# A change to a kernel

A Trainium2 kernel in raw Bass. Each change is traced through the code before it is run; then its result is given, and at the end why.

## The inputs

From the reference program:

~~~python
D_MODEL = 1024
BATCH = 1
SEQ = 256
DEPTH = 2
N_A_LAYERS = DEPTH // 2
N_B_LAYERS = DEPTH - N_A_LAYERS
D_FF = 2816
A_HEADS = 8
A_KEY_DIM = 128
A_VAL_DIM = D_MODEL // A_HEADS
A_FORGET_DIM = A_HEADS * A_KEY_DIM
A_VAL_WIDTH = A_HEADS * A_VAL_DIM
A_IN_WIDTH = 2 * A_FORGET_DIM + 2 * A_VAL_WIDTH
A_CHUNK = 64
B_WINDOWS = (128, 512, 2048)
B_DILATIONS = (1, 4, 16)
B_GROUPS = 3
B_HEADS = 16
B_HEAD_DIM = D_MODEL // B_HEADS
B_QKV_WIDTH = B_GROUPS * B_HEADS * B_HEAD_DIM
B_BLOCK = 128
NUM_BUCKETS = 32
MAX_DISTANCE = 2048
EPS = 1e-6
N_A_LAYERS_2 = DEPTH // 2
N_B_LAYERS_2 = DEPTH - N_A_LAYERS_2
HEAD_DIM = 64
SB_HEADS = D_MODEL // HEAD_DIM
SWA_Q_HEADS = D_MODEL // HEAD_DIM
SWA_KV_HEADS = 4
SWA_GROUP = SWA_Q_HEADS // SWA_KV_HEADS
WINDOW = 128
Q_BLOCK = 128
ROPE_THETA = 10000.0
RMS_EPS = 1e-6
FFN_RES_SCALE = 0.5
_drawn_inputs = setup_inputs
def setup_inputs(seed=0):
    out = dict(first_inputs(seed))
    for name, value in second_inputs(seed + 1).items():
        if name != "x":
            out[name + "_2"] = value
    return out
def setup_inputs(seed=0):
    import zlib
    import numpy as np
    out = dict(_drawn_inputs(seed))
    spreads = {}
    factors = {'k_gain': 3.381,
     'b_q_gain': 3.607,
     'ffn1_norm_2': 6.31,
     'mix_norm_2': 4.928,
     'ffn2_norm_2': 7.312,
     'kv_norm_2': 8.0,
     'swa_sinks_2': 166.074,
     'final_norm_2': 23.987}
    for name, (base, spread) in spreads.items():
        noise = np.random.default_rng([zlib.crc32(name.encode()), seed]).standard_normal(out[name].shape)
        drawn = base * np.exp(spread * noise) if base else spread * noise
        out[name] = __import__('jax').numpy.asarray(drawn.astype(out[name].dtype))
    for name, factor in factors.items():
        out[name] = (out[name] * factor).astype(out[name].dtype)
    return out
~~~

## The kernel

This version passes the check below. Parts that the changes do not touch are left out, as marked.

~~~python
import math
from contextlib import ExitStack
import numpy as np
import concourse.bass as bass
from concourse import mybir
ALU = mybir.AluOpType
ACT = mybir.ActivationFunctionType
AX = mybir.AxisListType
F32 = mybir.dt.float32
F32R = mybir.dt.float32r
I32 = mybir.dt.int32
P = 128
T = 256
D = 1024
# ... lines 15 to 19 left out
NPAIR = KC // 2
# ... lines 21 to 25 left out
HEADS = 16
HD = 64
GROUPS = 3
# ... lines 29 to 33 left out
CLASSES = 4
OF_CLASS = T // CLASSES
SHIFTS = 2 * CLASSES - 1
BIAS_AT = ((0, SHIFTS * P), (SHIFTS * P, P), (SHIFTS * P + P, P))
BIAS_COLS = (SHIFTS + 2) * P
BIAS_PRODUCTS = (((0, 0, 2 * T),), ((0, 2 * T, SHIFTS * P),), ((1, SHIFTS * P, (SHIFTS + 1) * P), (2, (SHIFTS + 1) * P, BIAS_COLS)))
A_HEADS = 8
LEVELS = 8
HALF_BLOCK = P // 2
# ... lines 43 to 83 left out
    for half in range(2):
# ... lines 85 to 94 left out
    half = HD // 2
# ... lines 96 to 100 left out
    for (w, dil), (first, cols) in zip(zip(WINDOWS, DILATIONS), BIAS_AT):
# ... lines 102 to 108 left out
def build_program(nc, io, upto=None):
    ctx = ExitStack()
    def sb(name, shape, dt=F32, stack=ctx):
        return stack.enter_context(nc.sbuf_tensor(name, shape, dt))
    def sem(name):
        return ctx.enter_context(nc.semaphore(name))
# ... lines 115 to 119 left out
    def stage(name, kind, count, per_fill=1):
        assert len(kinds) % 2 == 0 and fills[0] % 2 == 0
        stages[name] = {"base": len(kinds), "count": count, "kind": kind, "fill": fills[0]}
        kinds.extend([kind] * count)
        fills[0] += count // per_fill
    for layer in layers:
# ... lines 126 to 130 left out
        if layer == "dil":
            stage("dil", "k8", 3 * GROUPS * HEADS // 4)
        if layer == "stick":
            stage("stick", "k8", 3 * HEADS // 4)
        if layer == "swa_kv":
            stage("swa_kv", "k8", 2)
        if layer == "swa":
            stage("swa", "k8", HEADS // 4)
# ... lines 139 to 141 left out
    rows = 0
    for name, n in (("norm_gain", 6 * KC), ("kv_norm", KC), ("ffn1_norm_2", 2 * KC), ("mix_norm_2", 2 * KC),
                    ("ffn2_norm_2", 2 * KC), ("kv_norm_2", KC), ("final_norm_2", KC)):
        GAIN[name] = rows
        rows += n
    GAIN_ROWS = rows
# ... lines 148 to 165 left out
    update_of = {name: e for e, (name, _) in enumerate(updates)}
# ... lines 167 to 175 left out
    whi = sb("whi", [P, 2, SLOT], F32R)
    wlo = sb("wlo", [P, 2, SLOT], F32R)
    shift = sb("shift", [P, 8])
    x = sb("x", [P, KC, T])
# ... lines 180 to 190 stand in the diff
    rbx8 = sb("rbx8", [BUCKETS + 1, GROUPS * P], F32, spare)
    onehot = sb("onehot", [BUCKETS + 1, BIAS_COLS], F32, spare)
    rows_late = sb("rows_late", [P, P], F32, spare)
    aux_in = sb("aux_in", [P, P], F32, spare)
# ... lines 195 to 205 left out
    AUX = 2 * A_HEADS + 1 + 2 * GROUPS
    aux = sb("aux", [P, AUX])
    q_gain = sb("q_gain", [P, GROUPS])
# ... lines 209 to 213 left out
    sinks = sb("sinks", [P, HEADS])
# ... lines 215 to 245 left out
    region.close()
    init = ExitStack()
    x_in = sb("x_in", [P, T // P, D], F32, init)
# ... lines 249 to 255 stand in the diff
    OUT_TURNED = (0, 1, 2, 7)
    BANK_LAST = 3
    BANK_SUM = 2
# ... lines 259 to 279 left out
    bias_in, bias_masked, bias_made, bias_copied, bias_stored = [sem(n) for n in ("bias_in", "bias_masked", "bias_made", "bias_copied", "bias_stored")]
# ... lines 281 to 329 left out
    def by_class(ap):
        return ap.rearrange("p (c i k) -> p c k i", c=2, k=CLASSES)
    def classes(ap):
        return ap.rearrange("p (c k i) -> p c k i", c=2, k=CLASSES)
    def ordered(ap, e, which):
# ... lines 335 to 337 left out
        return ap.rearrange("p (k i) -> p i k", k=CLASSES) if by_classes else ap.rearrange("p (i k) -> p i k", k=CLASSES)
    def class_tokens(ap, tile):
        return ap.rearrange("p (i a r) -> p a r i", a=2, r=2)[:, tile, :, :]
    def r_of(e):
        return r[:, e % 2:e % 2 + 1, :].broadcast_to([P, 2, T])
    def hidden(i, part):
        return hT[:, bass.ds(2 * i, 2), part, :]
    def wide(bank, part):
        return ps[:, bank:bank + 2, T * part:T * (part + 1)]
# ... lines 347 to 352 left out
    before = dict(zip(order[1:], order))
# ... lines 354 to 388 left out
    HG_SLOTS = HG_QFI + HG_UNITS
    HG_TICKS = HG_SLOTS + NPAIR
    HG_SCORES = 3
    HG_OUT = 2
# ... lines 393 to 399 stand in the diff
    HG_PAIRED = 6
    def hg_decays(t):
        heads = [hd for hd in hg_heads(t, 1) if t < HG_PAIRED]
        return heads + [hd for hd in hg_heads(t, 1) + hg_heads(t, 0) if t >= HG_PAIRED and t % 3 == 0]
# ... lines 404 to 424 left out
    HG_OWN = (LEVELS - 1) * P
    HG_CROSS = HG_OWN + T
    DL_TILE = T + P
    region = ExitStack()
    dl_t = sb("dl_t", [P, 2, 2 * T], F32, region)
    dl_q = sb("dl_q", [P, GROUPS, 2 * T], F32, region)
    dl_k = sb("dl_k", [P, 2, GROUPS, 2 * T], F32, region)
    dl_v = sb("dl_v", [P, 2, T // P, 4 * HD], F32, region)
    dl_w = sb("dl_w", [P, 2, CLASSES, 4 * HD], F32, region)
    dl_bias = sb("dl_bias", [P, 2, 2 * DL_TILE], F32, region)
    dl_S = sb("dl_S", [P, 2, 2 * DL_TILE], F32, region)
    dl_PT = sb("dl_PT", [P, 2, 2 * DL_TILE], F32, region)
# ... lines 437 to 449 left out
    dl_bias_in0, dl_bias_in1 = [sem(n) for n in ("dl_bias_in0", "dl_bias_in1")]
# ... lines 451 to 453 left out
    DL_UNIT = 3 * GROUPS
    DL_UNITS = HEADS // 4
    DL_SLOTS = DL_UNIT * DL_UNITS
    DL_TICKS = DL_SLOTS + NPAIR
# ... lines 458 to 468 stand in the diff
        if point == 3:
            return 0
        return point // 2 - 1 if point % 2 == 0 and 2 <= point // 2 < DL_SLOTS else None
    def dl_slot(t):
        return t // DL_UNIT, t % DL_UNIT, t % DL_UNIT >= 2 * GROUPS
    def dl_qk_number(t):
        u, j, _ = dl_slot(t)
        return 2 * GROUPS * u + min(j, 2 * GROUPS)
    def dl_heads(point, steps):
        return [hd for two in dl_due(point, steps) for hd in (2 * two, 2 * two + 1)]
# ... lines 479 to 487 stand in the diff
        if dl_split(hd, tile):
            return ps[:, DL_BANK:DL_BANK + 3, DL_TILE:]
        return ps[:, DL_BANK + 2 * (hd % 2) + 1 - tile, 0:DL_TILE].rearrange("p (b n) -> p b n", b=3)
    def dl_packed(hd):
        return hd >= HEADS - 2
    def dl_all_of(hd):
        return hd - hd % 2 + 2 if dl_packed(hd) else hd + 1
    def dl_turned_out(hd):
        first = 2 * DL_TILE * (hd % 2) if dl_packed(hd) else 0
        bank = DL_BANK if dl_packed(hd) else DL_BANK + 2 * (hd % 2)
        return ps[:, bank:DL_BANK + 4 if first == 0 else DL_BANK + 3, :].rearrange("p b n -> p (b n)")[:, first:first + 2 * DL_TILE]
# ... lines 499 to 519 left out
    SK_UNITS = HEADS // 4
# ... lines 521 to 539 left out
    def rope_of(which):
        return rope[:, which:which + 1, :].broadcast_to([P, 2, T])
# ... lines 542 to 572 left out
    block = ctx.enter_context(nc.Block())
    @block.sync
    def _(sp):
        sp.dma_start(x_in[:, :, :], io["x"].rearrange("b (t p) d -> p (b t) d", p=P)).then_inc(x_arrived, 16)
        def load(n, n2, par, kind, source):
            k = 0
            for half, (_, size, chunks) in enumerate(HALVES[kind]):
                sp.wait_ge(lo_done, 2 * n + half + 1)
                sp.dma_start(raw[:, 2 * par + half, :size].rearrange("p (k w) -> p k w", w=W2),
                             source(k, k + chunks)).then_inc(w_arrived[2 * par + half], 16)
# ... lines 583 to 603 left out
        def rows_of(name, w):
            st = stages[name]
            with sp.Fori(0, NPAIR // 2) as i:
                for j in range(2):
                    n, _, par = at(st, i, j)
                    for half in range(2):
                        sp.wait_ge(lo_done, 2 * n + half + 1)
                        sp.dma_start(raw[:, 2 * par + half, :D], w[bass.ds(4 * P * i + P * (2 * j + half), P), :]).then_inc(w_arrived[2 * par + half], 16)
# ... lines 612 to 643 left out
        for half in range(2):
            cols = slice(D // 2 * half, D // 2 * (half + 1))
            for t in range(T // P):
                sp.wait_ge(final_copied[t], half + 1)
                sp.dma_start(io["out"][0, P * t:P * (t + 1), cols], out_sb[:, t, cols]).then_inc(out_stored, 16)
        sp.wait_ge(out_stored, 2 * 16 * (T // P))
    @block.tensor
    def _(pe):
        pe.sem_inc(slot_done, 2)
        pe.sem_inc(first_half_done, 2)
        def products(n, n2, par, kind, hi, lo, fill, bank, wait_x=None, mid=None):
# ... lines 655 to 674 left out
        def value_products(n, n2, par, kind, hi, lo, fill, bank, mid=None):
# ... lines 676 to 693 left out
        def wide_products(n, n2, par, kind, moving, fill, bank, waits, first=True, last=True, chunk0=0, mid=None):
# ... lines 695 to 733 left out
        def ffn(f):
            st, e = stages[f"up{f}"], reads[f"up{f}"]
            def body(i, waits):
                for j in range(2):
                    sums = waits and j == 1 and norms[f"up{f}"] != norms.get(before.get(f"up{f}"))
# ... lines 739 to 791 left out
        def hgrn():
# ... lines 793 to 796 left out
            def late(t):
# ... lines 798 to 817 left out
                for hd in hg_heads(t, 3):
# ... lines 819 to 824 left out
                    for half in range(2):
                        for level in range(LEVELS - 2):
                            for n in range(2):
                                at0 = P * level + P // 2 * half + HALF_BLOCK // 2 * n
                                block = P * half + HALF_BLOCK * n
                                E = hg_E[:, hd % HG_DEEP, level, block:block + HALF_BLOCK]
                                keys = E if level else hg_k[:, par, first + block:first + block + HALF_BLOCK]
                                nc.tensor.matmul(hg_all[HALF_BLOCK * n:HALF_BLOCK * (n + 1), at0:at0 + HALF_BLOCK // 2], keys, hg_half(E, level, 1),
                                                 start=True, stop=True, tile_position=(0, HALF_BLOCK * n))
                        for n in range(2):
                            at0 = HG_OWN + P * half + HALF_BLOCK * n
# ... lines 836 to 838 left out
                        at0 = P * (LEVELS - 2) + P // 2 * half
                        E = hg_E[:, hd % HG_DEEP, LEVELS - 2, P * half:P * (half + 1)]
# ... lines 841 to 844 left out
            for t in range(HG_TICKS):
# ... lines 846 to 851 left out
                else:
                    if t == HG_SLOTS:
                        pe.wait_ge(hg_oln, sum(start + 5 < HG_SLOTS for start in HG_START))
                        pe.wait_ge(bias_copied, GROUPS)
# ... lines 856 to 865 left out
                if t in HG_BIAS_AT:
                    g = HG_BIAS_AT.index(t)
                    if g:
                        pe.wait_ge(bias_copied, g)
                    else:
                        pe.wait_ge(bias_masked, 2)
                    for group, first, end in BIAS_PRODUCTS[g]:
                        at0 = first - BIAS_PRODUCTS[g][0][1]
                        mm = nc.tensor.matmul(ps[:, HG_BIAS_BANK, at0:at0 + end - first], rbx8[:, P * group:P * (group + 1)], onehot[:, first:end],
                                              start=True, stop=True)
                    mm.then_inc(bias_made, 1)
        def dil():
            st, e, ek = stages["dil"], reads["dil"], reads["dil"] - 1
            def steps(point):
                slot = dl_projected(point)
# ... lines 881 to 890 left out
                for two in dl_due(point, DL_PV):
                    u, c = divmod(two, 2)
                    pe.wait_ge(dl_PTd, 2 * two + 2)
                    pe.wait_ge(evac_done, st["fill"] + DL_UNIT * u + DL_UNIT - 1 + 3)
# ... lines 895 to 901 left out
                    for kind in range(CLASSES):
                        at0 = OF_CLASS * kind
                        for odd in range(2):
                            w = dl_w[:, u % 2, kind, HD * (2 * c + odd):HD * (2 * c + odd + 1)]
                            mm = nc.tensor.matmul(ps[HD * odd:HD * (odd + 1), DL_OUT, T * c + at0:T * c + at0 + OF_CLASS], w,
                                                  dl_PT[:, odd, 2 * T + at0:2 * T + at0 + OF_CLASS], start=False, stop=kind == CLASSES - 1,
                                                  tile_position=(0, HD * odd), skip_group_check=True)
                    mm.then_inc(dl_pv, 1)
                for hd in dl_heads(point, DL_TURN):
# ... lines 911 to 915 left out
                    for tile in range(2):
                        probs = dl_probs(dl_S[:, hd % 2, :], tile)
                        for half in range(2):
                            near = dl_near(tile) + P * half
                            nc.tensor.transpose(out[:, T * half + P * tile:T * half + P * (tile + 1)], probs[:, near:near + P], ident)
# ... lines 921 to 923 left out
                for two in dl_due(point, DL_SCORES):
                    u, c = divmod(two, 2)
                    pe.wait_ge(dl_qkd, 2 * GROUPS * (u + 1))
                    if two:
                        pe.wait_ge(dl_PTd, 2 * two)
                    def near(hd, tile, half=None):
                        rows, first = dl_rows(hd), T * c
                        queries = dl_q[rows, 0, first + P * tile:first + P * (tile + 1)]
# ... lines 932 to 945 stand in the diff
                                                          start=True, stop=True, tile_position=(rows.start, HD * half))
                        return mm
                    even, odd = 2 * two, 2 * two + 1
                    if odd < HEADS - 1:
                        for tile in (1, 0):
                            near(even, tile)
                            near(odd, tile)
                        far((even, odd), 1)
                        far((even, odd), 0).then_inc(dl_scored, 2)
                    else:
                        near(even, 1)
                        near(odd, 1)
                        near(even, 0)
                        far((odd,), 1)
                        far((even,), 1)
                        far((even,), 0).then_inc(dl_scored, 1)
                        pe.wait_ge(dl_scored, even + 1)
                        far((odd,), 0)
                        near(odd, 0, 0)
                        near(odd, 0, 1).then_inc(dl_scored, 1)
            pe.wait_ge(xk_ready, k_before[ek] + KC)
            for t in range(DL_TICKS):
                if t < DL_SLOTS:
# ... lines 969 to 971 left out
                    if values:
                        value_products(n, n // 2, n % 2, "k8", hi, lo, st["fill"] + t, t % 2, mid=lambda: steps(2 * t))
                    else:
                        products(n, n // 2, n % 2, "k8", hi, lo, st["fill"] + t, t % 2,
                                 wait_x=(xg_ready, g_before[e]) if t == 1 else None, mid=lambda: steps(2 * t))
                    if t == 0:
                        sum_squares(e)
                else:
                    if t == DL_SLOTS:
                        pe.wait_ge(dl_ln, 2 * GROUPS * DL_UNITS)
                    out_slot("dil_out", t - DL_SLOTS, dl_oT, 8, lambda: steps(2 * t))
                steps(2 * t + 1)
        def stick():
# ... lines 985 to 997 left out
            def late(t):
                for u in sk_scores_at(t):
# ... lines 1000 to 1002 left out
                    mask = sk_mask[:, :].unsqueeze(1).broadcast_to([P, 2, P])
                    pe.wait_ge(sk_const, 4)
                    for c in range(2):
                        for scores, at0 in ((sk_first, 0), (sk_second, P)):
                            for odd in range(2):
                                rows, first = slice(HD * odd, HD * (odd + 1)), T * c + at0
# ... lines 1009 to 1058 left out
        def swa():
# ... lines 1060 to 1078 left out
            def late(t):
# ... lines 1080 to 1092 left out
                for u in sw_at(t, 1):
# ... lines 1094 to 1098 left out
                    for a, tile in ((0, 0), (1, 1), (2, 0), (3, 1), (0, 1), (1, 0), (2, 1), (3, 0)):
                        c, odd = divmod(a, 2)
                        rows, first = slice(HD * odd, HD * (odd + 1)), T * c + P * tile
                        keys = T if tile else P
# ... lines 1103 to 1168 left out
    def _(act):
        own = CONST_AT["blk64"][0]
        act.dma_start(cst[:, 0:own], io["consts"][:, 0:own]).then_inc(const_in, 16)
        rows = lambda name, n: bass.AP(io[name].tensor, 0, [[P, n], [1, P]])
        act.dma_start(rows_in[0:FIRST_ROWS, :], rows("norm_gain", FIRST_ROWS)).then_inc(rows_arrived, 16)
        nc.scalar.preload_act_table_set("natural_log_exp_and_others")
        def split_high(n, n2, par, kind, halves=(0, 1)):
# ... lines 1176 to 1178 left out
            for half in halves:
# ... lines 1180 to 1182 left out
                nc.scalar.activation(whi[:, par, off:off + size], raw[:, 2 * par + half, :size], ACT.Copy).then_inc(hi_done, 1)
        def last_chunks(fill):
            act.wait_ge(ss_ready, LAST)
            for half, c in enumerate((KC - 2, KC - 1)):
# ... lines 1187 to 1189 left out
                nc.scalar.activation(fin[:, c, :], x[:, c, :], ACT.Copy, scale=gains[:, col:col + 1]).then_inc(final_y, 1)
        def high_x(e, m, fill):
# ... lines 1192 to 1203 left out
            for c in range(2 * m, 2 * m + 2) if e == LAST else ():
                col = GAIN["final_norm_2"] + c
                nc.scalar.activation(fin[:, c, :], x[:, c, :], ACT.Copy, scale=gains[:, col:col + 1]).then_inc(final_y, 1)
        def norm(e, cols=T):
            act.wait_ge(ms_ready, e + 1)
            nc.scalar.activation(ms_ln[:, 0:cols], ms[:, 0:cols], ACT.Ln).then_inc(ms_ln_done, 1)
            act.wait_ge(ms_ln_done, e + 1)
            nc.scalar.activation(r0[:, 0:cols], ms_ln[:, 0:cols], ACT.Exp, scale=-0.5).then_inc(r0_ready, 1)
# ... lines 1212 to 1214 left out
        def ffn(f):
            st = stages[f"up{f}"]
            def body(i):
# ... lines 1218 to 1222 left out
                nc.scalar.activation(pair(gate[:, :]), wide(UP_BANKS[0], 0), ACT.Copy).then_inc(gate_copied, 1)
# ... lines 1224 to 1235 left out
                nc.scalar.activation(pair(h[:, :]), wide(UP_BANKS[1], 0), ACT.Copy).then_inc(h_copied, 1)
                split_high(*ahead_of(st, i, 1), (1,))
                act.wait_ge(h_made, p + 1)
                nc.scalar.activation(hidden(i, 0), pair(h[:, :]), ACT.Copy).then_inc(hhi_done, 1)
            first_to_last(act, FPAIRS, body)
            st = stages[f"down{f}"]
            if f == 1:
                act.wait_ge(bias_stored, 16 * BIAS_STORES)
# ... lines 1244 to 1253 left out
        def hgrn():
            st = stages["hgrn"]
            def sigmoid_exp(n, out, source, scale):
                act.wait_ge(hg_d, n)
                nc.scalar.activation(out, source, ACT.Exp, scale=scale).then_inc(hg_e, 1)
# ... lines 1259 to 1274 left out
            def late(t):
# ... lines 1276 to 1282 left out
                for u in hg_split(t):
                    act.wait_ge(hg_og, u + 1)
                    nc.scalar.activation(hg_oT[0][:, 2 * u:2 * u + 2, :], hg_out[:, 2 * u:2 * u + 2, :], ACT.Copy).then_inc(hg_ohi, 1)
                for hd in hg_heads(t, 4):
                    act.wait_ge(hg_o, hd + 1)
                    if hd:
# ... lines 1289 to 1310 stand in the diff
                    if t % 3 == 2 and t - 1 < HG_PAIRED:
                        decays(t - 1)
                    if t == 0:
                        split_high(*ahead_of(st, 0, 0), (0,))
# ... lines 1315 to 1323 left out
                    if j == 1:
# ... lines 1325 to 1337 left out
                        for a in range(2):
                            hd, cols = 2 * u + a, slice(T * a, T * (a + 1))
                            ex = nc.scalar.activation(hg_k[:, u % 2, cols], ck[:, cols], ACT.Exp, scale=-1.0, bias=ln_oml[:, hd:hd + 1])
                        ex.then_inc(hg_s, 1)
                        act.wait_ge(hg_s, 3 * u + 2)
                        for a in range(2):
                            hd, cols = 2 * u + a, slice(T * a, T * (a + 1))
                            lf = nc.scalar.activation(c[:, cols], c[:, cols], ACT.Ln, scale=oml[:, hd:hd + 1], bias=lb[:, hd:hd + 1])
# ... lines 1346 to 1348 left out
                    if j == 2:
# ... lines 1350 to 1354 left out
                        for tt in range(T // P):
                            op = nc.scalar.activation(hg_v[:, u % 2, tt, :], bank_of(st["fill"] + t)[:, W2 * tt:W2 * (tt + 1)], ACT.Copy,
# ... lines 1357 to 1359 left out
                        sigmoid_exp(HG_QFI + u + 1, hg_gate(u), hg_gate(u), -1.0)
                        sigmoid_end(HG_QFI + u + 1, hg_gate(u))
                    if t % 3 == 0:
                        decays(t)
# ... lines 1364 to 1371 stand in the diff
        def dil():
            st, e = stages["dil"], reads["dil"]
            def load_bias(hd):
# ... lines 1375 to 1387 stand in the diff
                    n = dl_qk_number(slot)
                    act.wait_ge(dl_ss, n + 1)
                    if n:
                        act.wait_ge(dl_qkd, n)
# ... lines 1392 to 1396 left out
                for two in dl_due(point, DL_PV):
                    u, c = divmod(two, 2)
                    if c == 1:
                        act.wait_ge(dl_pv, two + 1)
                        nc.scalar.activation(by_class(flat(dl_oT[0][:, 2 * u:2 * u + 2, :])), classes(ps[:, DL_OUT, :]), ACT.Copy).then_inc(dl_ohi, 1)
                for hd in dl_heads(point, DL_TURN):
# ... lines 1403 to 1405 left out
                    nc.scalar.activation(dl_PT[:, hd % 2, :], dl_turned_out(hd), ACT.Copy).then_inc(dl_PTd, 1)
                for hd in dl_heads(point, DL_SCORES):
                    act.wait_ge(dl_neg, hd + 1)
                    for tile in (1, 0):
                        probs = dl_probs(dl_S[:, hd % 2, :], tile)
# ... lines 1411 to 1416 stand in the diff
                n = dl_qk_number(t)
                act.wait_ge(evac_done, st["fill"] + t + 3)
                if n:
                    act.wait_ge(dl_sqlo, n)
                    act.wait_ge(dl_ss, n)
# ... lines 1422 to 1429 stand in the diff
                    n = st["base"] + t
                    split_high(n + 2, (n + 2) // 2, n % 2, kinds[n + 2], (0,))
                    if t == 0:
                        nc.scalar.activation(dl_blk[:, :], const("blk64"), ACT.Copy).then_inc(dl_blkr, 1)
                    if not dl_slot(t)[2]:
                        if t == 0:
                            act.wait_ge(acc_done, NPAIR * (e + 1))
                        squared(t)
                    if t == 0:
# ... lines 1439 to 1444 stand in the diff
        def stick():
            st = stages["stick"]
            def early(t):
                for u in sk_sums_at(t):
                    act.wait_ge(sk_sum, u + 1)
                    nc.scalar.activation(sk_w[:, u, :], sk_all, ACT.Exp).then_inc(sk_wr, 1)
            def late(t):
                for u in sk_scores_at(t):
# ... lines 1453 to 1462 left out
                    for odd in range(2):
                        own = slice(3 * T * odd, 3 * T * (odd + 1))
                        act.wait_ge(sk_spd, 2 * u + odd + 1)
                        nc.scalar.activation(sk_hi[:, own], sk_sp[:, own], ACT.Copy).then_inc(sk_hid, 1)
                for u in sk_values_at(t):
                    act.wait_ge(sk_pv, u + 1)
                    nc.scalar.activation(flat(sk_oT[0][:, 2 * u:2 * u + 2, :]), ps[:, SK_OUT, :], ACT.Copy).then_inc(sk_ohi, 1)
            for t in range(SK_TICKS):
                n = st["base"] + t
                early(t)
                if t < SK_SLOTS:
                    if t == 0:
                        split_high(*ahead_of(st, 0, 0), (0,))
                        stage_norm("stick")
                        for tile, name in ((sk_mask, "neg_mask"), (sk_ident, "ident"), (sk_suffix, "neg_suffix"), (sk_ones, "neg_ones")):
                            nc.scalar.activation(tile[:, :], const(name), ACT.Copy).then_inc(sk_const, 1)
# ... lines 1479 to 1482 left out
        def swa_kv():
# ... lines 1484 to 1494 left out
            nc.scalar.activation(flat(kdup[:, :, :]), ps[:, KV_DUP:KV_DUP + 2, :].rearrange("p b n -> p (b n)"), ACT.Copy).then_inc(kv_dupd, 1)
        def swa():
            st = stages["swa"]
            def early(t):
                for u in sw_at(t, 3):
# ... lines 1500 to 1502 left out
                    nc.scalar.activation(sw_PT[:, :], sw_turn, ACT.Copy).then_inc(sw_PTd, 1)
            def late(t):
                for u in sw_at(t, 3):
                    act.wait_ge(sw_pv, u + 1)
                    nc.scalar.activation(flat(sw_oT[0][:, 2 * u:2 * u + 2, :]), ps[:, SW_OUT, :], ACT.Copy).then_inc(sw_ohi, 1)
# ... lines 1508 to 1530 left out
        for half in range(2):
# ... lines 1532 to 1536 left out
        for name in GAIN:
            if name != "norm_gain":
                n = int(np.prod(io[name].shape)) // P
                first = GAIN[name] - FIRST_ROWS
                act.dma_start(rows_late[first:first + n, :], rows(name, n)).then_inc(late_arrived, 16)
        act.dma_start(aux_in[0:2 * A_HEADS, :], rows("a_lb_logits", 2 * A_HEADS)).then_inc(late_arrived, 16)
        act.dma_start(aux_in[2 * A_HEADS:2 * A_HEADS + 1, :], io["a_out_gain"]).then_inc(late_arrived, 16)
        for n, name in enumerate(("k_gain", "b_q_gain")):
            src = bass.AP(io[name].tensor, 0, [[HD, GROUPS], [0, 2], [1, HD]])
            first = 2 * A_HEADS + 1 + GROUPS * n
            act.dma_start(aux_in[first:first + GROUPS, :].rearrange("g (a d) -> g a d", a=2), src).then_inc(late_arrived, 16)
        act.dma_start(sinks[:, :], bass.AP(io["swa_sinks_2"].tensor, 0, [[0, P], [1, HEADS]])).then_inc(late_arrived, 16)
# ... lines 1549 to 1567 left out
        for half in range(2):
# ... lines 1569 to 1571 left out
    def _(dve):
        dve.sem_inc(lo_done, 4)
        dve.sem_inc(evac_done, 2)
        def split_low(n, n2, par, kind, halves=(0, 1)):
# ... lines 1576 to 1597 left out
        def norm(e, between=None, cols=T, bank=BANK_SUM):
            dve.wait_ge(ss_ready, e + 1)
            nc.vector.tensor_scalar(ms[:, 0:cols], ps[:, bank, 0:cols], 1.0 / D, EPS, ALU.mult, ALU.add).then_inc(ms_ready, 1)
# ... lines 1601 to 1603 left out
            nc.vector.scalar_tensor_tensor(newton[:, 0, 0:cols], r0[:, 0:cols], -0.5, r0[:, 0:cols], ALU.mult, ALU.mult).then_inc(newton_a, 1)
            dve.wait_ge(newton_a, e + 1)
            nc.vector.tensor_tensor(newton[:, 1, 0:cols], newton[:, 0, 0:cols], ms[:, 0:cols], ALU.mult).then_inc(newton_b, 1)
# ... lines 1607 to 1611 left out
            else:
                nc.vector.scalar_tensor_tensor(r[:, e % 2, 0:cols], newton[:, 1, 0:cols], 1.5, r0[:, 0:cols], ALU.add, ALU.mult).then_inc(r_ready, 1)
# ... lines 1614 to 1625 left out
        def class_values(g, u, fill):
            for tile in range(2):
                for half in range(2):
                    rows, out = slice(HD * half, HD * (half + 1)), slice(HD * (g - 1), HD * g)
# ... lines 1630 to 1632 left out
        def norm_columns(nth, e, by_classes=False):
            dve.wait_ge(r_ready, e + 1)
            for tt in range(T // P):
                if tt or nth:
                    dve.wait_ge(r_col_ready, T // P * nth + tt)
# ... lines 1638 to 1641 left out
            dve.wait_ge(r_col_ready, T // P * (nth + 1))
# ... lines 1643 to 1646 left out
        def last_chunks(f, m, st):
            for half, c in enumerate((KC - 2, KC - 1)):
# ... lines 1649 to 1652 left out
                bank = ps[:, DOWN_BANKS[m % 2] + half, :]
                nc.vector.scalar_tensor_tensor(x[:, c, :], bank[:, T:2 * T], 0.5, x[:, c, :], ALU.mult, ALU.add).then_inc(half_added, 1)
                dve.wait_ge(half_added, NPAIR * f + m + half + 1)
                nc.vector.scalar_tensor_tensor(x[:, c, :], bank[:, 0:T], 0.5, x[:, c, :], ALU.mult, ALU.add).then_inc(evac_done, 1)
# ... lines 1657 to 1713 left out
        def hgrn():
# ... lines 1715 to 1760 left out
            nc.vector.tensor_copy(rbx8[:, :].rearrange("p (n k) -> p n k", k=REPEAT), rbx[:, :].unsqueeze(2).broadcast_to([BUCKETS + 1, GROUPS * HEADS, REPEAT])).then_inc(bias_masked, 1)
            stage_norm("hgrn", lambda: split_low(*ahead_of(st, 0, 0), (0,)))
            norm_columns(0, e)
            for t in range(HG_TICKS):
                if t < HG_SLOTS:
# ... lines 1766 to 1796 left out
                    else:
# ... lines 1798 to 1801 left out
                        for a in range(2):
                            cols = slice(T * a, T * (a + 1))
# ... lines 1804 to 1807 left out
                        for a in range(2):
                            hd, cols = 2 * u + a, slice(T * a, T * (a + 1))
                            nc.vector.scalar_tensor_tensor(ck[:, cols], ck[:, cols], ln_oml[:, hd:hd + 1], c[:, cols],
# ... lines 1811 to 1835 left out
        def dil():
            st, e, ek = stages["dil"], reads["dil"], reads["dil"] - 1
            def steps(point):
                slot = dl_projected(point)
                if slot is not None and not dl_slot(slot)[2]:
# ... lines 1841 to 1848 left out
                    else:
                        if u > 1:
                            dve.wait_ge(dl_scored, 4 * (u - 1))
                        op = nc.vector.scalar_tensor_tensor(dl_k[:, u % 2, g, :], dl_t[:, slot % 2, :], aux[:, HG_NORM + 1 + g:HG_NORM + 2 + g],
                                                            dl_rr[:, :], ALU.mult, ALU.mult)
                    op.then_inc(dl_qkd, 1)
                for two in dl_due(point, DL_PV):
# ... lines 1856 to 1860 left out
                for hd in dl_heads(point, DL_SCALE):
                    dve.wait_ge(dl_exp, hd + 1)
                    nc.vector.reciprocal(dl_rcp[:, hd % 2, :], dl_sum[:, hd % 2, :]).then_inc(dl_rd, 1)
                    dve.wait_ge(dl_rd, hd + 1)
                    for tile in (1, 0):
                        own = dl_probs(dl_S[:, hd % 2, :], tile)
                        op = nc.vector.tensor_scalar(own, own, dl_rcp[:, hd % 2, tile:tile + 1], None, ALU.mult)
# ... lines 1868 to 1874 stand in the diff
                        blocks = lambda ap: ap.rearrange("p (b n) -> p b n", b=3)
                        bias = dl_bias[:, hd % 2, 0:DL_TILE] if tile else dl_bias[:, hd % 2, T:T + DL_TILE]
                        nc.vector.tensor_tensor_reduce(blocks(dl_probs(dl_S[:, hd % 2, :], tile)), dl_scores(hd, tile), blocks(bias),
                                                       1.0, -3.0e38, ALU.add, ALU.max, dl_max[:, hd % 2, tile:tile + 1]).then_inc(dl_biased, 1)
                    dve.wait_ge(dl_biased, 2 * hd + 2)
                    nc.vector.tensor_scalar(dl_nmax[:, hd % 2, :], dl_max[:, hd % 2, :], -1.0, None, ALU.mult).then_inc(dl_neg, 1)
            nc.vector.tensor_scalar(q_gain[:, :], aux[:, HG_NORM + 1 + GROUPS:HG_NORM + 1 + 2 * GROUPS], HD ** -0.5, None, ALU.mult).then_inc(q_gain_ready, 1)
            dve.wait_ge(q_gain_ready, 1)
            nc.vector.tensor_copy(dl_r[:, 0, :].rearrange("p (k i) -> p i k", k=CLASSES),
                                  r[:, ek % 2, :].rearrange("p (i k) -> p i k", k=CLASSES)).then_inc(dl_r_ready, 1)
            dve.wait_ge(dl_r_ready, 1)
            norm_columns(1, ek, by_classes=True)
            for t in range(DL_TICKS):
                steps(2 * t)
                if t < DL_SLOTS:
# ... lines 1890 to 1892 left out
                    if values:
                        if u > 1:
                            dve.wait_ge(dl_pv, 2 * (u - 1))
                        if j == 2 * GROUPS:
                            scaled_values(dl_v[:, u % 2, :, :], st["fill"] + t)
                            steps(2 * t + 1)
                        else:
                            class_values(j - 2 * GROUPS, u, st["fill"] + t)
                            if j == DL_UNIT - 1:
                                steps(2 * t + 1)
                    else:
# ... lines 1904 to 1906 left out
                        if j % 2 == 0:
                            nc.vector.tensor_tensor(pair(dl_t[:, t % 2, :]), pair(bank_of(st["fill"] + t)), dl_r[:, :, :].broadcast_to([P, 2, T]),
# ... lines 1909 to 1923 left out
                if t >= DL_SLOTS or dl_slot(t)[1] not in (2 * GROUPS, DL_UNIT - 1):
                    steps(2 * t + 1)
# ... lines 1926 to 1986 left out
        def swa():
# ... lines 1988 to 1999 left out
            def late(t):
# ... lines 2001 to 2004 left out
                for u in sw_at(t, 1):
# ... lines 2006 to 2008 left out
                    for a in range(4):
                        for tile in range(2):
                            keys = T if tile else P
# ... lines 2012 to 2017 left out
                    nc.vector.tensor_tensor(sw_sink[:, u % 2, :, :], sw_nmax[:, u % 2, :, :],
                                            sinks[:, 4 * u:4 * u + 4].unsqueeze(1).broadcast_to([P, 2, 4]), ALU.add).then_inc(sw_dm, 1)
            def last(t):
                for u in sw_at(t, 2):
# ... lines 2022 to 2028 left out
                    nc.vector.tensor_tensor(own, own, sw_rcp[:, u % 2, 1, :].unsqueeze(2).broadcast_to([P, 4, T]), ALU.mult).then_inc(sw_sc1, 1)
# ... lines 2030 to 2074 left out
        norm(LAST, cols=T // P, bank=BANK_LAST)
        dve.wait_ge(final_turned, 1)
        for half in range(2):
# ... lines 2078 to 2080 left out
    def _(pool):
# ... lines 2082 to 2150 left out
        def swa():
            st = stages["swa"]
            for u in range(SW_UNITS + 1):
# ... lines 2154 to 2158 left out
                if u:
                    pool.wait_ge(sw_rd, u)
                    own = sw_S[:, (u - 1) % 2, 4 * T:6 * T].rearrange("p (a k) -> p a k", a=4)
                    nc.gpsimd.tensor_tensor(own, own, sw_rcp[:, (u - 1) % 2, 0, :].unsqueeze(2).broadcast_to([P, 4, P]), ALU.mult).then_inc(sw_sc0, 1)
# ... lines 2163 to 2185 left out
def kernel(**inputs):
# ... lines 2187 to 2191 left out
    io = {name: nc.dram_tensor(f"in_{name}", a.shape, F32, kind="ExternalInput").ap() for name, a in arrays.items()}
    io["out"] = nc.dram_tensor("out", (1, T, D), F32, kind="ExternalOutput").ap()
# ... lines 2194 to 2196 left out
~~~

## The check

Each version is built for the chip and then run in the instruction-level simulator with its race detector on. The run must end, and the outputs must be finite and agree with the reference within bounds. A version can fail by a data race, a semaphore race, a deadlock, NaN or inf, wrong values, a read of memory that it has not written, or a refusal by the build. The simulator fills memory that was never written with NaN and refuses most reads of bytes that still belong to an earlier tile.

## Change 1, to the kernel above

~~~diff
--- before.py
+++ after.py
@@ -180,11 +180,13 @@
     xg = sb("xg", [P, KC, 2, T], F32R)
     xg_hi, xg_lo = [xg[:, :, n, :] for n in range(2)]
     REPEAT = P // HEADS
-    NEAR_ROW, FAR_ROW = SHIFTS * P, 2 * P
-    NEAR_HEAD, FAR_HEAD = OF_CLASS * NEAR_ROW, OF_CLASS * FAR_ROW
-    FAR_TABLE = HEADS * NEAR_HEAD
-    NEAR_STORES, FAR_STORES = 4, 2
-    BIAS_STORES = NEAR_STORES + FAR_STORES
+    FAR_ROW, WIDE_ROW = 2 * P, SHIFTS * P + P
+    BIAS_ROW = FAR_ROW + WIDE_ROW
+    BIAS_HALF = HEADS * OF_CLASS * BIAS_ROW
+    NEAR_AT, LAST_AT = FAR_ROW, WIDE_ROW
+    BIAS_PIECES = [(1, 0, 0, WIDE_ROW, nth, 4) for nth in range(4)] + [(0, NEAR_AT, FAR_ROW + P, WIDE_ROW - FAR_ROW, nth, 4) for nth in range(4)]
+    BIAS_PIECES += [(half, to, 0, FAR_ROW, 0, 1) for half, to in ((0, 0), (0, LAST_AT), (1, LAST_AT))]
+    BIAS_STORES = len(BIAS_PIECES)
     spare = ExitStack()
     bias_rows = sb("bias_rows", [P, BIAS_COLS], F32, spare)
     rbx = sb("rbx", [BUCKETS + 1, GROUPS * HEADS], F32, spare)
@@ -249,7 +251,7 @@
     rows_in = sb("rows_in", [P, P], F32, init)
     out_sb = sb("out_sb", [P, T // P, D], F32, init)
     init.close()
-    bias_dram = nc.dram_tensor("bias_by_distance", (HEADS * (NEAR_HEAD + FAR_HEAD),), F32, kind="Internal").ap()
+    bias_dram = nc.dram_tensor("bias_by_distance", (2 * BIAS_HALF,), F32, kind="Internal").ap()
     ps = ctx.enter_context(nc.psum_tensor("ps", [P, 8, 2 * T], F32))
     UP_BANKS, DOWN_BANKS = (3, 0), (3, 5)
     X_BANKS = (0, 1, 5, 6)
@@ -393,7 +395,7 @@
     HG_VBANK = 7
     HG_BIAS_BANK = 6
     HG_BIAS_AT = (8, 10, 12)
-    HG_STORE = 12
+    HG_STORE = 14
     HG_NORM = 2 * A_HEADS
     HG_START = (2, 3, 5, 6, 8, 9, 11, 12)
     HG_GATE = tuple(max(HG_QFI + u + 1, HG_START[2 * u + 1] + 5) for u in range(HG_UNITS))
@@ -458,11 +460,13 @@
     DL_BANK = 3
     DL_OUT = 7
     DL_SCORES = (13, 17)
-    DL_SCALE = (14, 18)
-    DL_TURN = (16, 20)
-    DL_PV = (19, 22)
+    DL_SCALE = (14, 19)
+    DL_TURN = (16, 21)
+    DL_PV = (19, 23)
+    DL_LAST = {DL_SCALE: (14, 18), DL_TURN: (16, 20), DL_PV: (19, 22)}
     def dl_due(point, steps):
-        return [len(steps) * u + a for u in range(DL_UNITS) for a, at_half in enumerate(steps) if point == 2 * DL_UNIT * u + at_half]
+        of_unit = lambda u: DL_LAST.get(steps, steps) if u == DL_UNITS - 1 else steps
+        return [len(steps) * u + a for u in range(DL_UNITS) for a, at_half in enumerate(of_unit(u)) if point == 2 * DL_UNIT * u + at_half]
     def dl_projected(point):
         if point == 2 * DL_SLOTS - 1:
             return DL_SLOTS - 1
@@ -479,9 +483,9 @@
     def dl_probs(ap, tile):
         return ap[:, 0:DL_TILE] if tile else ap[:, DL_TILE:2 * DL_TILE]
     def dl_near(tile):
-        return 0 if tile else P
+        return P if tile else 0
     def dl_far(tile):
-        return T if tile else 0
+        return 0 if tile else T
     def dl_split(hd, tile):
         return hd == HEADS - 1 and tile == 0
     def dl_scores(hd, tile):
@@ -932,14 +936,14 @@
                         if half is None:
                             out, keys = ps[:, DL_BANK + 2 * (hd % 2) + 1 - tile, dl_near(tile):dl_near(tile) + T], dl_k[rows, u % 2, 0, first:first + T]
                         else:
-                            out, keys = dl_scores(hd, tile)[:, 1 + half, :], dl_k[rows, u % 2, 0, first + P * half:first + P * (half + 1)]
+                            out, keys = dl_scores(hd, tile)[:, half, :], dl_k[rows, u % 2, 0, first + P * half:first + P * (half + 1)]
                         return nc.tensor.matmul(out, queries, keys, start=True, stop=True, tile_position=(rows.start, 0))
                     def far(hds, tile):
                         for g in range(1, GROUPS):
                             for half in range(2):
                                 for hd in hds:
                                     rows, at0 = dl_rows(hd), T * c + OF_CLASS * (2 * tile + half)
-                                    bank = DL_BANK if dl_split(hd, tile) else DL_BANK + 2 * (hd % 2) + 1 - tile
+                                    bank = DL_BANK + 2 if dl_split(hd, tile) else DL_BANK + 2 * (hd % 2) + 1 - tile
                                     cols = (DL_TILE if dl_split(hd, tile) else dl_far(tile)) + OF_CLASS * (g - 1)
                                     mm = nc.tensor.matmul(ps[HD * half:HD * (half + 1), bank, cols:cols + OF_CLASS],
                                                           dl_q[rows, g, at0:at0 + OF_CLASS], dl_k[rows, u % 2, g, at0:at0 + OF_CLASS],
@@ -1289,22 +1293,22 @@
                         act.wait_ge(hg_oss, hd)
                     nc.scalar.activation(hg_osq[:, :], ps[:, HG_OUT, 0:T], ACT.Square).then_inc(hg_os2, 1)
                     nc.scalar.activation(hg_out[:, hd, :], ps[:, HG_OUT, 0:T], ACT.Copy).then_inc(hg_oc, 1)
-            def store_bias(at0, row, stores, nth, table):
+            def store_bias(half, to, source, cols, nth, stores):
                 rows = REPEAT // stores
-                act.dma_start(bass.AP(bias_dram.tensor, table + rows * row * nth, [[REPEAT * row, P], [row, rows], [1, row]]),
-                              bias_rows[:, at0:at0 + row].unsqueeze(1).broadcast_to([P, rows, row])).then_inc(bias_stored, 16)
+                first = BIAS_HALF * half + rows * BIAS_ROW * nth + to
+                act.dma_start(bass.AP(bias_dram.tensor, first, [[REPEAT * BIAS_ROW, P], [BIAS_ROW, rows], [1, cols]]),
+                              bias_rows[:, source:source + cols].unsqueeze(1).broadcast_to([P, rows, cols])).then_inc(bias_stored, 16)
             at_mask = CONST_AT["hg_mask"][0]
             act.dma_start(hg_mask[:, :, :].rearrange("p l t -> p (l t)"), io["consts"][:, at_mask:at_mask + (LEVELS - 1) * P]).then_inc(hg_mask_in, 16)
             for t in range(HG_TICKS):
                 if t == 1:
                     act.wait_ge(lb_steps, 2)
                     nc.scalar.activation(lbt[:, 0:2, :], lbt[:, 0:2, :], ACT.Exp).then_inc(lb_exp, 1)
-                if t - HG_STORE in range(NEAR_STORES):
-                    act.wait_ge(bias_copied, 2)
-                    store_bias(0, NEAR_ROW, NEAR_STORES, t - HG_STORE, 0)
-                if t - HG_STORE - NEAR_STORES in range(FAR_STORES):
-                    act.wait_ge(bias_copied, GROUPS)
-                    store_bias(NEAR_ROW, FAR_ROW, FAR_STORES, t - HG_STORE - NEAR_STORES, FAR_TABLE)
+                for nth, piece in enumerate(BIAS_PIECES):
+                    if t == min(HG_STORE + nth, HG_TICKS - 3 + nth // 3):
+                        if nth == 0:
+                            act.wait_ge(bias_copied, GROUPS)
+                        store_bias(*piece)
                 if t < HG_SLOTS:
                     u, j = hg_slot(t)
                     n = st["base"] + t
@@ -1364,8 +1368,9 @@
                     if t - 1 in HG_BIAS_AT:
                         g = HG_BIAS_AT.index(t - 1)
                         first, end = BIAS_PRODUCTS[g][0][1], BIAS_PRODUCTS[g][-1][2]
+                        to = 0 if g == GROUPS - 1 else FAR_ROW + first
                         act.wait_ge(bias_made, g + 1)
-                        nc.scalar.activation(bias_rows[:, first:end], ps[:, HG_BIAS_BANK, 0:end - first], ACT.Copy).then_inc(bias_copied, 1)
+                        nc.scalar.activation(bias_rows[:, to:to + end - first], ps[:, HG_BIAS_BANK, 0:end - first], ACT.Copy).then_inc(bias_copied, 1)
                 else:
                     late(t)
                     out_slot("hgrn_out", t - HG_SLOTS)
@@ -1375,13 +1380,9 @@
                 arrived = (dl_bias_in0, dl_bias_in1)[hd % 2]
                 for half in range(2):
                     rows = slice(OF_CLASS * half, OF_CLASS * (half + 1))
-                    for block in range(2):
-                        near = bass.AP(bias_dram.tensor, hd * NEAR_HEAD + P * (1 - half + 2 * block) + OF_CLASS - 1,
-                                       [[NEAR_ROW - 1, OF_CLASS], [P, CLASSES], [1, OF_CLASS]])
-                        act.dma_start(dl_bias[rows, hd % 2, DL_TILE * block:DL_TILE * block + T].rearrange("p (k j) -> p k j", k=CLASSES),
-                                      near).then_inc(arrived, 16)
-                    far = bass.AP(bias_dram.tensor, FAR_TABLE + hd * FAR_HEAD + OF_CLASS - 1, [[FAR_ROW - 1, OF_CLASS], [P, 2], [1, OF_CLASS]])
-                    act.dma_start(dl_bias[rows, hd % 2, T:T + P].rearrange("p (g x) -> p g x", g=2), far).then_inc(arrived, 16)
+                    src = bass.AP(bias_dram.tensor, BIAS_HALF * half + hd * OF_CLASS * BIAS_ROW + OF_CLASS - 1,
+                                  [[BIAS_ROW - 1, OF_CLASS], [P, BIAS_ROW // P], [1, OF_CLASS]])
+                    act.dma_start(dl_bias[rows, hd % 2, 0:T + DL_TILE].rearrange("p (b j) -> p b j", j=OF_CLASS), src).then_inc(arrived, 16)
             def steps(point):
                 slot = dl_projected(point)
                 if slot is not None and not dl_slot(slot)[2]:
@@ -1411,6 +1412,7 @@
                         ex = nc.scalar.activation(probs, probs, ACT.Exp, bias=dl_nmax[:, hd % 2, tile:tile + 1],
                                                   accum_out=dl_sum[:, hd % 2, tile:tile + 1])
                     ex.then_inc(dl_exp, 1)
+                for hd in dl_heads(point, DL_SCORES):
                     if hd + 2 < HEADS:
                         load_bias(hd + 2)
             def squared(t):
@@ -1422,8 +1424,6 @@
                 nc.scalar.activation(dl_sq[:, :], dl_t[:, t % 2, :], ACT.Square)
                 nc.scalar.activation(dl_sq_hi[:, :], dl_t[:, t % 2, :], ACT.Square).then_inc(dl_sqd, 1)
             act.wait_ge(bias_stored, 16 * BIAS_STORES)
-            for hd in range(2):
-                load_bias(hd)
             for t in range(DL_TICKS):
                 steps(2 * t)
                 if t < DL_SLOTS:
@@ -1439,6 +1439,8 @@
                         stage_norm("dil")
                     split_high(n + 2, (n + 2) // 2, n % 2, kinds[n + 2], (1,))
                     steps(2 * t + 1)
+                    if t in (3, 4):
+                        load_bias(t - 3)
                 else:
                     out_slot("dil_out", t - DL_SLOTS)
                     steps(2 * t + 1)
@@ -1868,7 +1870,7 @@
                     op.then_inc(dl_scaled, 1)
                 for hd in dl_heads(point, DL_SCORES):
                     dve.wait_ge(dl_scored, dl_all_of(hd))
-                    dve.wait_ge((dl_bias_in0, dl_bias_in1)[hd % 2], 96 * (hd // 2 + 1))
+                    dve.wait_ge((dl_bias_in0, dl_bias_in1)[hd % 2], 32 * (hd // 2 + 1))
                     if hd > 1:
                         dve.wait_ge(dl_turned, hd - 1)
                     for tile in (1, 0):
~~~

### Trace

1. Hunks in the diff's order.
- Constants: `BIAS_ROW`, `BIAS_HALF`, `BIAS_PIECES` and `BIAS_STORES` replace the near and far tables.
- `bias_dram` gets `2 * BIAS_HALF` elements.
- `HG_STORE` goes from 12 to 14.
- `DL_SCALE`, `DL_TURN`, `DL_PV` move by a point, with `DL_LAST` for the last unit, and `dl_due` uses it.
- `dl_near` and `dl_far` swap places inside a score tile (PSUM banks from `DL_BANK`).
- PE `near` with a half, and `far` of the split head, move to other banks of 3..5.
- `store_bias` takes pieces, and its issue ticks in `hgrn` change; it increments `bias_stored`.
- The `bias_rows` copies put far columns first.
- `load_bias` becomes one DMA per half, on `dl_bias_in0`/`dl_bias_in1`.
- The refill loop is separated from the exp loop; the first two loads move to ticks 3 and 4 of `dil`.
- DVE waits for 32 per load instead of 96.

2. Constants. `CLASSES` = 4, so `OF_CLASS` = 64 and `SHIFTS` = 7. `FAR_ROW` = 256, `WIDE_ROW` = 896 + 128 = 1024, `BIAS_ROW` = 1280. `BIAS_HALF` = 16 * 64 * 1280 = 1310720. `BIAS_PIECES` holds 4 + 4 + 3 = 11 entries, so `BIAS_STORES` = 11.

3. Does the piece layout cover each row? `bias_rows` is now far at 0..256 and shifts 0..6 at 256..1152: `to = 0` for g = 2, 256 + 0 for g = 0 (512 columns), 256 + 512 = 768 for g = 1 (384 columns), ending at 1152 = `BIAS_COLS`. Half 1 takes columns 0..1024 (far, shifts 0..5) and far again at 1024. Half 0 takes source 384, 768 columns, into 256..1024 (shifts 1..6), with far at 0 and at 1024. All 1280 columns of both halves are written, if all 11 pieces are issued. The repeat dimension is also complete: 4 stores of 2 rows, or 1 store of 8 rows, with `REPEAT` = 8.

4. Does the load match the score layout? `src` starts at row p, column 63 - p + 128 b + j, with b in 0..9 and j in 0..63, reaching at most 126 inside a block. The target is 640 columns. Tile 1 uses 0..384: far, then blocks 2..5, which are shifts 1 - half to 4 - half. Tile 0 uses 256..640: blocks 4..7, shifts 3 - half to 6 - half, then far. The old loads used `P * (1 - half + 2 * block)`, the same shifts. Scores put near at P for tile 1 and at 0 for tile 0, far at 0 and at 256. The layout agrees.

5. When is each piece issued? The loop is
`for t in range(HG_TICKS):` with `if t == min(HG_STORE + nth, HG_TICKS - 3 + nth // 3):`.
`HG_TICKS = HG_SLOTS + NPAIR` and `HG_SLOTS = HG_QFI + HG_UNITS`. `NPAIR` = `KC // 2` = 4, with KC = 1024 / 128 = 8. Eight heads are taken two per unit (`hd = 2 * u + a`), giving 4 units. The definitions of `HG_QFI` and `HG_UNITS` are left out, but the printed slots are j = 0, 1, 2 per unit for q, f, i, followed by gates at `HG_QFI + u`, so `HG_QFI` = 12. The input width is `A_IN_WIDTH` = 4096, which is 16 slots of 256, the same total. Hence `HG_SLOTS` = 16 and `HG_TICKS` = 20.

6. By hand, min(14 + nth, 17 + nth // 3):
- nth 0: min(14, 17) = 14.
- nth 1: 15. nth 2: 16.
- nth 3: min(17, 18) = 17.
- nth 4: min(18, 18) = 18.
- nth 5: min(19, 18) = 18.
- nth 6: min(20, 19) = 19; nth 7 and 8: 19.
- nth 9: min(23, 20) = 20.
- nth 10: min(24, 20) = 20.
The last t of the loop is 19. Tick 20 does not occur. Pieces 9 and 10, `(0, LAST_AT, ...)` and `(1, LAST_AT, ...)`, are never issued.

7. Is some other line able to issue them? The `store_bias` helper is local to `hgrn`, and its printed call is only in this loop. The old version issued its six stores at t = 12..17, all below 20. The total on `bias_stored` is therefore 9 * 16 = 144.

8. Who waits on it? In ACT's `ffn`, `if f == 1:` then `act.wait_ge(bias_stored, 16 * BIAS_STORES)`, which now asks for 176. At the start of ACT's `dil` the same wait for 176 stands. The count stops at 144, so ACT halts at the first of these. ACT then gives no further `hi_done`, `hhi_done` or norm increments; PE and DVE wait on ACT's products, and SP, waiting on `lo_done` and at the end on `out_stored`, never finishes. This is a hang on every schedule, given 20 ticks. Only a `HG_TICKS` of 24 or more would issue nth 9 at 23, and the 16-slot count excludes that.

9. Does anything fail before it? The first piece waits `bias_copied` >= 3; the copies are at t = 9, 11, 13 and precede tick 14 on ACT, so the wait is met. The stores write disjoint DRAM ranges: half 1 columns 0..1024, half 0 columns 256..1024 and 0..256. The stores run from ACT's queue, HWDGE, and the Trainium skill states a completion adds 16 in all, so each counts fully. The PE wait on `bias_copied` at `HG_SLOTS` is unchanged. Nothing here fails sooner.

10. Remaining places, past the hang. The split head writes far to bank 5 and near halves to banks 3 and 4, matching `dl_scores` blocks 0, 1, 2; DVE's `dl_all_of` waits for 16 on both packed heads, so it does not read while PE writes those banks. `load_bias` gives two DMAs of 16 per head, so 32 * (hd // 2 + 1) is the full count. The first loads, after ticks 3 and 4 (points up to 9), precede `DL_SCORES` at point 13. The refill of `hd + 2` follows the wait on `dl_neg` for hd, which DVE raises after its bias read. The later `DL_SCALE`, `DL_TURN`, `DL_PV` points keep each unit's order; some of their partner lines are left out.

11. Weighing. The layout arithmetic is consistent throughout, but two of the eleven stores fall on tick `HG_TICKS`, one past the loop, while `BIAS_STORES` still counts them. ACT's wait for 176 on `bias_stored` can reach only 144. The forecast is a hang at ACT's first such wait, certain on every schedule, and met before `dil` can read the unwritten DRAM columns.

Verdict before the run: it deadlocks (chance of passing: 4 in 100).

### Result

The version deadlocked.

~~~text
DeadlockException: Deadlock detected!
simulate(): machine quiescent with 17 timeline(s) still parked — deadlock:
  core 0 I-12094: parked on SemWait { wait: SyncWait { sync_type: semaphore, id: 127, ant_name: Some("bias_stored"), wait_mode: sem_ge_imm, wait_value: Some(176), wait_reg: None }, receive_overhead_ns: 4 }
  core 0 I-15007: parked on SemWait { wait: SyncWait { sync_type: semaphore, id: 104, ant_name: Some("hi_done"), wait_mode: sem_ge_imm, wait_value: Some(149), wait_reg: None }, receive_overhead_ns: 7 }
  core 0 I-17377: parked on SemWait { wait: SyncWait { sync_type: semaphore, id: 132, ant_name: Some("acc_done"), wait_mode: sem_ge_imm, wait_value: Some(13), wait_reg: None }, receive_overhead_ns: 8 }
[cut]
~~~

## Trying a fix

Steps 6 to 8 found it: I-12094 is parked on `bias_stored` for 176, which is 11 stores of 16, because `nth // 3` puts pieces 9 and 10 on tick `HG_TICKS`. The waits on `hi_done` for 149 and `acc_done` for 13 appear likely to follow from that halt.

~~~diff
--- before.py
+++ after.py
@@ -1306,5 +1306,5 @@
                     nc.scalar.activation(lbt[:, 0:2, :], lbt[:, 0:2, :], ACT.Exp).then_inc(lb_exp, 1)
                 for nth, piece in enumerate(BIAS_PIECES):
-                    if t == min(HG_STORE + nth, HG_TICKS - 3 + nth // 3):
+                    if t == min(HG_STORE + nth, HG_TICKS - 3 + nth // 4):
                         if nth == 0:
                             act.wait_ge(bias_copied, GROUPS)
~~~

With eleven pieces, `nth // 4` is at most 2, so no piece falls later than `HG_TICKS - 1`. At 20 ticks the pieces go one each at 14 to 17, four at 18 and three at 19, giving 176 on `bias_stored`. The fill is then complete before the loads. The remaining risk is a fault in `dil` that the hang hid, in the swapped banks or moved points; the printed layout and waits agree, so passing is likely. Chance of passing: 87 in 100.

The patched version passed the check.

The run confirms that all eleven stores are issued and the wait for 176 is met; it passed in the simulator, and the patched version was not run on a chip. The patch cures the fault and adds no wait. It keeps the whole change and gives up only some of the spread: four stores share tick 18, where no tick of the failing version had more than three. The moved `DL_SCALE`, `DL_TURN` and `DL_PV` points were not tested alone.

## Why change 1 failed

The deciding rule is in the code: a wait for at least a count is met only if that many increments are issued. Before the change, `t - HG_STORE in range(NEAR_STORES)` and the far line after it put six stores on the consecutive ticks 12 to 17, inside the loop, and `BIAS_STORES` was their sum. A chip would hang in the failing version as well (not run).

The trace in hindsight. Steps 6 and 8 decided it, and both hold. Step 5 inferred `HG_QFI` as 12 and 4 units from left-out definitions; the result fits 20 ticks, though any `HG_TICKS` below 24 would lose both pieces too. The patched version shows that the layout of steps 3 and 4 and the moved loads of step 10 hold in the simulator. Partner lines of the new `DL_SCALE`, `DL_TURN` and `DL_PV` points remain unseen.

To carry over. When a change spreads a list of issues over loop ticks by a formula, evaluate it for the last entries against the loop's last index, and compare the increments actually issued with the constant the wait uses.
